# A change to a kernel

A Trainium2 kernel in raw Bass. Each change is traced through the code before it is run; then its result is given, and at the end why.

## The inputs

From the reference program:

~~~python
D_MODEL = 2048
BATCH = 1
SEQ = 256
DEPTH = 2
MEM_TOKENS = 256
EPS = 1e-6
ROPE_THETA = 10000.0
Q_BLOCK = 128
MLA_HEADS = D_MODEL // 256
QK_NOPE_DIM = 128
QK_ROPE_DIM = 64
QK_HEAD_DIM = QK_NOPE_DIM + QK_ROPE_DIM
V_HEAD_DIM = 128
Q_LORA_RANK = D_MODEL // 4
KV_LORA_RANK = D_MODEL // 8
MLA_WIDTH = MLA_HEADS * V_HEAD_DIM
CONV_WIDTH = D_MODEL // 4
CONV_K = 3
MEM_HEADS = 4
MEM_HEAD_DIM = D_MODEL // 16
MEM_WIDTH = MEM_HEADS * MEM_HEAD_DIM
MIX_WIDTH = MLA_WIDTH + CONV_WIDTH + MEM_WIDTH
IN_SPLITS = (Q_LORA_RANK, KV_LORA_RANK, QK_ROPE_DIM, CONV_WIDTH, CONV_WIDTH, CONV_WIDTH, MEM_WIDTH, MIX_WIDTH)
IN_COLS = Q_LORA_RANK + KV_LORA_RANK + QK_ROPE_DIM + 3 * CONV_WIDTH + MEM_WIDTH + MIX_WIDTH
DEPTH_2 = 1
GRID_W = 64
CTX_LEN = 256
N_MIXERS = 3
N_MOD = 6
MLP_HIDDEN = 4 * D_MODEL
NORM_EPS = 1e-6
FNET_GROUPS = 8
FNET_GROUP_DIM = D_MODEL // FNET_GROUPS
HGRN_EXPAND = 128
HGRN_HEADS = D_MODEL // HGRN_EXPAND
HGRN_DK = HGRN_EXPAND
HGRN_CHUNK = 16
def setup_inputs(seed=0):
    out = dict(first_inputs(seed))
    for name, value in second_inputs(seed + 1).items():
        if name != "x":
            out[name + "_2"] = value
    return out
def setup_inputs(seed=0):
    import zlib
    import numpy as np
    out = dict(_drawn_inputs(seed))
    spreads = {}
    factors = {'q_norm_g': 8.0, 'kv_norm_g': 8.0, 'mem_norm_g': 8.0, 'b_mod_2': 6.4, 'norm_g_2': 4.31}
    for name, (base, spread) in spreads.items():
        noise = np.random.default_rng([zlib.crc32(name.encode()), seed]).standard_normal(out[name].shape)
        drawn = base * np.exp(spread * noise) if base else spread * noise
        out[name] = __import__('jax').numpy.asarray(drawn.astype(out[name].dtype))
    for name, factor in factors.items():
        out[name] = (out[name] * factor).astype(out[name].dtype)
    return out
~~~

## The kernel

This version passes the check below. Parts that the changes do not touch are left out, as marked.

~~~python
from contextlib import ExitStack
import concourse.bass as bass
from concourse import mybir
F32 = mybir.dt.float32
F32R = mybir.dt.float32r
I32 = mybir.dt.int32
BF16 = mybir.dt.bfloat16
ALU = mybir.AluOpType
ACT = mybir.ActivationFunctionType
AX_X = mybir.AxisListType.X
P = 128
D = 2048
SEQ = 256
MT = SEQ // P
KT = D // P
DEPTH = 2
HEADS, NOPE, ROPE, VD = 8, 128, 64, 128
QHEAD = NOPE + ROPE
QL, KVL = 512, 256
QLT, KVT = QL // P, KVL // P
CW = 512
CT = CW // P
MH = 4
MIX = HEADS * VD + CW + MH * P
FF = 4 * D
EPS = 1e-6
NMOD = 6
MODCOLS = NMOD * D
C_Q = 0
C_KV = C_Q + QL
C_GB = C_KV + KVL + ROPE
C_GC = C_GB + CW
C_XIN = C_GC + CW
C_QM = C_XIN + CW
C_GATE = C_QM + MH * P
UNITW = 2048
RAW = 4
HIR = 4
CREDIT = 8
AHEAD = 3
LO_POOL = 4
GROUPS = (
# ... lines 43 to 48 left out
NG = len(GROUPS)
UNIT_AT = [sum(g[3] for g in GROUPS[:i]) for i in range(NG + 1)]
LU = UNIT_AT[-1]
LH = 2 * LU
H_AT = [2 * u for u in UNIT_AT]
G_OF = {name: i for i, name in reversed(list(enumerate(g[0] for g in GROUPS)))}
assert LU % RAW == 0 and LH % HIR == 0 and NG % 2 == 1
def acc_of(g):
    return (g + 1) % 2
def group_of(s):
    return max(g for g in range(NG) if H_AT[g] <= s)
ACT_READS = [0, 0] + [g for g in range(1, NG) if GROUPS[g][0] not in ("xin", "gb")]
DVE_READS = [g for g in range(NG) if GROUPS[g][0] in ("uq", "xin", "gb", "gate", "wo")]
ACC_CREDIT = 2
MK_END = H_AT[1] - 2
READS_ACT, READS_DVE = len(ACT_READS), len(DVE_READS)
MU = 96
MCH = MU // 8
MRING = 3
MOD_LEAD = 4
def mod_unit(s):
    return MOD_AT.index(s) if s in MOD_AT else None
GATE_PART = (2, 0, 1, 3)
QK_AT = [59 + 3 * h for h in range(HEADS)] + [84 + 3 * h for h in range(MH)]
NH = HEADS + MH
PT_LAG, PV_LAG = 4, 6
SUM_LAG, ROT_LAG, ROW_LAG, HI_LAG = 2, 4, 7, 8
C_CONV = 2 * KT + QLT + KVT
G_CONST = C_CONV + 3 * CT + 10
MOD_AT = [s for s in range(H_AT[1], LH) if not H_AT[G_OF["uq"]] <= s < H_AT[G_OF["xin"]] + 2][:MU]
X_AT = 0
X_T_AT = 8
LAT_AT = (H_AT[G_OF["gc"] - 1], H_AT[G_OF["gc"]] + 1)
M3_BUSY = [q + PV_LAG for q in QK_AT] + [LAT_AT[1] + ROW_LAG]
MOD_T_AT = [min(t for t in range(MOD_AT[8 * c + 7] + 6, LH) if t - 1 not in M3_BUSY) for c in range(MCH)]
MEM_AT = {f: 4 * (f // 4 - 1) + f % 4 // 2 for f in range(4, KT)}
MEM_HEAD = {f: LH - 10 + 2 * f for f in range(4)}
ENDED = {H_AT[g + 1]: g for g in range(NG)}
PI = 3.1415925
INV_TURN = 0.15915494309189535
ROUNDER = 12582912.0
TURN_PARTS = (6.28125, 0.001934051513671875, 1.255422830581665e-06, 2.430840251310684e-10)
def half_of(s):
    g = GROUPS[group_of(s)]
    return g[2] * g[4] // 2
def build_program(nc, x, memt, positions, small, w_in, w_uq, w_ukv, w_mk, w_mv, w_o, post_g,
                  consts, rope_c, dft, cvec, bmod, ng2, w_mod, w_fnet, w_mlp_in, w_mlp_out, out):
    scratch = nc.dram_tensor("mod_rows", [2 * KT, P], F32).ap()
    ctx = ExitStack()
    with ctx:
        origin = nc.sbuf_base + (-nc.sbuf_base) % 64
        def at(name, shape, kb, dt=F32):
            return nc.alloc_sbuf_tensor_at(name, shape, dt, offset=origin + int(kb * 1024))
        def sem(name):
            return ctx.enter_context(nc.semaphore(name))
# ... lines 104 to 110 left out
        X = at("X", [P, MT, D], 112)
        A = 128
# ... lines 113 to 118 left out
        U = at("U", [P, CT, SEQ + 2], A + 6)
        junk = at("junk", [P, D], A, BF16)
        memr = at("memr", [P, 2, 4, SEQ], A + 4)
        rows = at("rows", [2 * KT, P], A)
        O = at("O", [P, KT, SEQ], A + 12)
        qpe = at("qpe", [P, HEADS // 2, SEQ], A + 28)
        kn = at("kn", [P, HEADS, SEQ], A + 32)
        kpe = at("kpe", [P, SEQ], A + 40)
        V = at("V", [P, MT, HEADS * VD], A + 41)
        mkT = at("mkT", [P, MH, SEQ], A + 49)
        mv = at("mv", [P, MT, MH * P], A + 53)
        cosT = at("cosT", [P, SEQ], A + 57)
        sinT = at("sinT", [P, SEQ], A + 58)
        swap = at("swap", [P, SEQ], A + 59)
# ... lines 133 to 138 left out
        msq = at("msq", [P, KT, SEQ], 32)
        diag = at("diag", [P, MT, P], A + 12)
        csx = at("csx", [P, MT, 2 * SEQ], A + 14)
        otok = at("otok", [P, MT, D], A + 12)
        memh = at("memh", [P, 8, SEQ], A + 28, F32R)
        meml = at("meml", [P, 8, SEQ], A + 36, F32R)
        post = at("post", [P, D], A + 44)
        gate = at("gate", [P, CT, SEQ], A + 6)
        AB = at("AB", [P, KT, SEQ], 32)
        pq = at("pq", [P, 2, 2, SEQ], 48)
        mix = at("mix", [P, 2, 2, SEQ], 52)
        rowb = [at(f"rowb{i}", [P, D], A + 44 + 8 * i) for i in range(2)]
        rel = at("rel", [P, CT, SEQ], A + 28)
        sqr = at("sqr", [P, CT, SEQ], A + 32)
        vtmp = at("vtmp", [P, 4, SEQ], A + 36)
        fin = [at(f"fin{i}", [P, D], A + 36 + 8 * i) for i in range(2)]
        modw = [at(f"modw{i}", [P, 1024], A + 61 + 4 * i) for i in range(MRING)]
        cs = at("cs", [P, MT, 2 * SEQ], A + 61)
        modacc = at("modacc", [P, 2, 512], A + 73)
# ... lines 158 to 163 left out
        R = at("R", [P, 2 * KT], m + 1.4375)
# ... lines 165 to 167 left out
        cv = at("cv", [P, 3 * KT], m + 1.75)
        ropev = at("ropev", [P, 2], m + 1.9375)
        sc = at("sc", [P, 64], m + 1.96875)
        SS, MS, RS = 0, 4, 8
        LS, LM, LR = 12, 16, 20
        NM, RSUM, RINV = 24, 28, 32
        PS = 36
        OS, OM, OR = 44, 46, 48
        POW, EPSC, MX = 50, 52, 54
        modS = at("modS", [P, 4 * MCH], m + 2.25)
        assert origin + (m + 2.4375) * 1024 <= nc.sbuf_top
        acc = [ctx.enter_context(nc.psum_tensor(f"acc{i}", [P, 1024], F32)) for i in range(2)]
        M = [ctx.enter_context(nc.psum_tensor(f"M{i}", [P, 512], F32)) for i in range(4)]
        MODCOL = 480
# ... lines 182 to 184 left out
        acc_act, acc_dve = sem("acc_act"), sem("acc_dve")
# ... lines 186 to 188 left out
        vec_in, rope_in, c_in, dft_in = map(sem, ("vec_in", "rope_in", "c_in", "dft_in"))
        ones_set, pow_set = sem("ones_set"), sem("pow_set")
        rope_step, ang_ready, sin_ready, c_exp, c_ready = map(sem, ("rope_step", "ang_ready", "sin_ready", "c_exp", "c_ready"))
# ... lines 192 to 194 left out
        mem_sq, mem_add, mem_sum, mem_ss, mem_rstd, mem_rot, mem_T, mem_row, mem_xn, mem_hi, mem_lo = map(sem, (
            "mem_sq", "mem_add", "mem_sum", "mem_ss", "mem_rstd", "mem_rot", "mem_T", "mem_row", "mem_xn", "mem_hi", "mem_lo"))
        x_ss, x_rstd, x_diag, x_T, x_hi, x_lo = map(sem, ("x_ss", "x_rstd", "x_diag", "x_T", "x_hi", "x_lo"))
        residual_done = sem("residual_done")
        LN = ("raw", "sq", "sum", "ss", "rstd", "rot", "row", "val", "hi", "lo")
# ... lines 200 to 205 left out
        row_sq, o_ss, o_rstd, x_new, zero_set = map(sem, ("row_sq", "o_ss", "o_rstd", "x_new", "zero_set"))
        mod_in = [sem(f"mod_in{i}") for i in range(MRING)]
        mod_used, mod_step, mod_T, mod_out, mod_done = map(sem, ("mod_used", "mod_step", "mod_T", "mod_out", "mod_done"))
        r_ready, r_T, rows_ready, rows_out = map(sem, ("r_ready", "r_T", "rows_ready", "rows_out"))
        row_in = [sem(f"row_in{i}") for i in range(2)]
        csx_ready, ab_ps, ab_out, ab_val, f_ps, f_pq, f_mix, f_hi, f_lo = map(sem, (
            "csx_ready", "ab_ps", "ab_out", "ab_val", "f_ps", "f_pq", "f_mix", "f_hi", "f_lo"))
        x2_T, x2_val, x2_hi, x2_lo = map(sem, ("x2_T", "x2_val", "x2_hi", "x2_lo"))
        m_rel, m_sq, m_hi, m_lo = map(sem, ("m_rel", "m_sq", "m_hi", "m_lo"))
        fin_dve, fin_pool = sem("fin_dve"), sem("fin_pool")
        stored = sem("stored")
        FN_H, ML_H = DEPTH * LH, DEPTH * LH + 32
        LO0 = DEPTH * (LH - LH // LO_POOL)
        ACT0 = DEPTH * READS_ACT + ACC_CREDIT
        DVE0 = DEPTH * READS_DVE + ACC_CREDIT
        DVE1 = DVE0 + 4 + 1
        def load_unit(sp, base, u, dst, src):
            sp.wait_ge(half_used, base + 2 * (u - RAW) + 2 + CREDIT)
            sp.dma_start(dst, src).then_inc(raw_in[u % RAW], 16)
        def weight_rows(w, k0, nk, c0, n):
            return w[k0 * P:(k0 + nk) * P, c0:c0 + n].rearrange("(k p) n -> p k n", p=P)
        def slot(u, nk, n):
            return raw[u % RAW][:, 0:nk * n].rearrange("p (k n) -> p k n", k=nk)
        def split_hi(act, base, s, n):
            u = s // 2
            act.wait_ge(raw_in[u % RAW], 2 * base + 16 * (u // RAW + 1))
            act.wait_ge(half_used, base + s - HIR + 1 + CREDIT)
            nc.scalar.activation(whi[s % HIR][:, 0:n], raw[u % RAW][:, (s % 2) * n:(s % 2) * n + n],
                                 ACT.Copy).then_inc(hi_ready, 1)
        def split_lo(engine, unit, base, s, n, done):
            u = s // 2
            engine.wait_ge(hi_ready, base + s + 1)
            part = slice((s % 2) * n, (s % 2) * n + n)
            unit.tensor_tensor(wlo[u % RAW][:, part], raw[u % RAW][:, part],
                               whi[s % HIR][:, 0:n].bitcast(F32), ALU.subtract).then_inc(done, 1)
        def of_pool(s):
            return s % LO_POOL == LO_POOL - 1
        def mm(o, a, b, start, stop):
            return nc.tensor.matmul(o, a, b, start=start, stop=stop, skip_group_check=True)
        def halves(s, width, nk):
            n = nk * width
            hi = whi[s % HIR][:, 0:n].rearrange("p (k n) -> p k n", n=width)
            lo = wlo[s // 2 % RAW][:, (s % 2) * n:(s % 2) * n + n].rearrange("p (k n) -> p k n", n=width)
            return hi, lo
        def fm_half(s, ps, act_in, cols, k0, nk, first, last, width):
            hi, lo = halves(s, width, nk)
            ah, al = act_in
            for kk in range(nk):
                k = k0 + kk
                for t, col in enumerate(cols):
                    o = ps[:, t * SEQ:(t + 1) * SEQ]
                    mm(o, col(hi[:, kk, :]), ah[:, k, :], first and kk == 0 and t % 2 == 0, False)
                    mm(o, col(hi[:, kk, :]), al[:, k, :], False, False)
                    w = mm(o, col(lo[:, kk, :]), ah[:, k, :], False, last and kk == nk - 1)
            return w
        def tm_half(s, ps, act_in, k0, nk, first, last, width):
            hi, lo = halves(s, width, nk)
            ah, al = act_in
            for kk in range(nk):
                k = k0 + kk
                for t in range(MT):
                    o = ps[:, t * width:(t + 1) * width]
                    tok = slice(t * P, (t + 1) * P)
                    mm(o, ah[:, k, tok], hi[:, kk, :], first and kk == 0, False)
                    mm(o, ah[:, k, tok], lo[:, kk, :], False, False)
                    w = mm(o, al[:, k, tok], hi[:, kk, :], False, last and kk == nk - 1)
            return w
        def ukv_half(s, ps, k, first, last):
            hi, lo = halves(s, 512, 1)
            fm_half(s, ps, (kvh, kvl), [lambda w: w[:, 0:NOPE], lambda w: w[:, 256:256 + NOPE]], k, 1, first, last, 512)
            def vcols(w):
                return w[:, 0, :].rearrange("p (h c) -> p h c", h=2)[:, :, NOPE:NOPE + VD]
            for t in range(MT):
                o = ps[:, 512 + t * SEQ:512 + (t + 1) * SEQ].rearrange("p (h c) -> p h c", h=2)
                tok = slice(t * P, (t + 1) * P)
                mm(o, kvh[:, k, tok], vcols(hi), first and t == 0, False)
                mm(o, kvh[:, k, tok], vcols(lo), False, False)
                w = mm(o, kvl[:, k, tok], vcols(hi), False, last)
            return w
        four = [lambda w, t=t: w[:, t * P:(t + 1) * P] for t in range(4)]
        def normed_T(f):
            for t in range(MT):
                w = mm(M[f % 4][:, t * P:(t + 1) * P], X[:, t, f * P:(f + 1) * P], diag[:, t, :], t == 0, t == MT - 1)
            return w
        block = ctx.enter_context(nc.Block())
        @block.sync
        def _(sp):
# ... lines 293 to 296 left out
                def load_mem(b):
                    sp.dma_start(memr[:, b % 2, :, :], memt[4 * b:4 * b + 4].rearrange("k p n -> p k n")).then_inc(memr_in[b % 2], 16)
                def of_layer(w):
                    return w[bass.ds(l, 1)].rearrange("a k n -> (a k) n")
                w_mod_l = w_mod.rearrange("k (l n) -> l k n", l=DEPTH)[bass.ds(l, 1)].rearrange("a k n -> (a k) n")
                def load_mods(u):
                    for s in (2 * u - MOD_LEAD, 2 * u - MOD_LEAD + 1):
                        j = mod_unit(s)
                        if j is not None:
                            sp.wait_ge(mod_used, l * MU + j + 1)
                            sp.dma_start(modw[j % MRING][:, :].rearrange("p (k n) -> p k n", k=2),
                                         weight_rows(w_mod_l, 2 * (j % 8), 2, 512 * (j // 8), 512)).then_inc(mod_in[j % MRING], 16)
# ... lines 309 to 359 left out
                        u = 4 * n + i
                        load_unit(sp, ML_H + 64 * q, u, slot(u, 4, 512),
                                  weight_rows(w1 if n < 4 else w2, 4 * i, 4, 512 * (n % 4), 512))
            for t in range(MT):
                sp.wait_ge(residual_done, 2 * DEPTH + 4 + t + 1)
                sp.dma_start(out[t * P:(t + 1) * P, :], X[:, t, :]).then_inc(stored, 16)
            sp.wait_ge(stored, 32)
        @block.gpsimd
        def _(pool):
            nc.gpsimd.memset(ones[:, :], 1.0).then_inc(ones_set, 1)
            nc.gpsimd.memset(sc[:, POW:POW + 2], -0.5).then_inc(pow_set, 1)
            nc.gpsimd.memset(sc[:, EPSC:EPSC + 2], EPS).then_inc(pow_set, 1)
            nc.gpsimd.memset(otok[:, :, :], 0.0).then_inc(zero_set, 1)
            pool.wait_ge(pow_set, 2)
            def rstd(s0, m0, r0, step, done):
                nc.gpsimd.tensor_tensor(sc[:, m0:m0 + 2], sc[:, s0:s0 + 2], sc[:, EPSC:EPSC + 2], ALU.add).then_inc(pool_step, 1)
                pool.wait_ge(pool_step, step)
                nc.gpsimd.tensor_tensor(sc[:, r0:r0 + 2], sc[:, m0:m0 + 2], sc[:, POW:POW + 2], ALU.pow).then_inc(done, 1)
            pool.wait_ge(mem_ss, 1)
            rstd(SS, MS, RS, 1, mem_rstd)
            pool.wait_ge(mem_row, 1)
            for f in range(8):
                nc.gpsimd.tensor_tensor(memr[:, f // 4, f % 4, :], memx[:, f, :], mrow[:, :], ALU.mult).then_inc(mem_xn, 1)
            with pool.Fori(0, DEPTH) as l:
                def norm_mem(b, n):
                    pool.wait_ge(memr_in[b % 2], 32 * l + 16 * n)
                    for i in range(4):
                        own = memr[:, b % 2, i, :]
                        nc.gpsimd.tensor_tensor(own, own, mrow[:, :], ALU.mult).then_inc(mem_xn, 1)
                for s in range(LH):
                    if s == 0:
                        pool.wait_ge(o_ss, l + 1)
                        rstd(OS, OM, OR, l * 4 + 2, o_rstd)
                    if of_pool(s + AHEAD):
                        split_lo(pool, nc.gpsimd, l * LH, s + AHEAD, half_of(s + AHEAD), lo_pool)
                    if s == 0:
                        norm_mem(2, 1)
                    if s == 2:
                        norm_mem(3, 1)
                    if s == X_AT + 4:
                        pool.wait_ge(x_ss, l + 1)
                        rstd(SS + 2, MS + 2, RS + 2, l * 4 + 3, x_rstd)
                    for i in range(2):
                        if s == LAT_AT[i] + SUM_LAG + 1:
                            pool.wait_ge(lat[i]["ss"], l + 1)
                            rstd(LS + 2 * i, LM + 2 * i, LR + 2 * i, l * 4 + 4 + i, lat[i]["rstd"])
                    if s == MEM_HEAD[0] - 4:
                        norm_mem(0, 2)
                        norm_mem(1, 2)
            n = DEPTH * 4 + 1
            for i in range(2):
                pool.wait_ge(o_ss, DEPTH + 1 + i)
                rstd(OS, OM, OR, n + 2 * i + 1, o_rstd)
                pool.wait_ge(x_ss, DEPTH + 1 + i)
                rstd(SS + 2, MS + 2, RS + 2, n + 2 * i + 2, x_rstd)
            for f in range(KT):
                pool.wait_ge(x2_hi, f + 1)
                nc.gpsimd.tensor_tensor(Hlo[:, f, :], vtmp[:, f % 4, :], Hhi[:, f, :].bitcast(F32), ALU.subtract).then_inc(x2_lo, 1)
            pool.wait_ge(row_in[1], 16)
            pool.wait_ge(acc_dve, DVE1 + 16)
            nc.gpsimd.tensor_tensor(fin[1][:, :], otok[:, 1, :], rowb[1][:, :], ALU.mult).then_inc(fin_pool, 1)
            pool.wait_ge(o_ss, DEPTH + 3)
            rstd(OS, OM, OR, n + 5, o_rstd)
        @block.scalar
        def _(act):
            def squares(src, c, at_step, done, ready=None, ready_at=0):
                for t in range(MT):
                    act.wait_ge(sq_step, at_step + t + 1)
                    if ready is not None:
                        act.wait_ge(ready, ready_at + t + 1)
                    w = nc.scalar.activation(junk[:, :], src[:, t, :], ACT.Square, scale=D ** -0.5, accum_out=sc[:, c + t:c + t + 1])
                    w.then_inc(sq_step, 1)
                act.wait_ge(sq_step, at_step + MT + 1)
                act.sem_inc(done, 1)
            def flat(ap):
                return ap.rearrange("p h n -> p (h n)")
            def row_squares(a, n):
                for t in range(MT):
                    q = junk[:, t * 512 + 1024 * (n % 2):(t + 1) * 512 + 1024 * (n % 2)]
                    w = nc.scalar.activation(q, a[:, t * 512:(t + 1) * 512], ACT.Square, scale=D ** -0.5,
                                             accum_out=sc[:, PS + 4 * t + n:PS + 4 * t + n + 1])
                    w.then_inc(row_sq, 1)
            def round_mem(base, of_layer, f):
                act.wait_ge(mem_xn, of_layer + f + 1)
                if f >= 8:
                    act.wait_ge(half_used, base + 4 * (f // 4 - 2) + 3 + f % 4 // 2 + CREDIT)
                nc.scalar.activation(memh[:, f % 8, :], memr[:, f // 4 % 2, f % 4, :], ACT.Copy,
                                     scale=gs[:, KT + f:KT + f + 1]).then_inc(mem_hi, 1)
            act.dma_start(ropev[:, :], rope_c).then_inc(rope_in, 16)
            act.dma_start(pos[:, :], positions.partition_broadcast(P)).then_inc(rope_in, 16)
            act.dma_start(ident[:, :], consts).then_inc(ident_in, 16)
            act.dma_start(cv[:, 0:KT], cvec).then_inc(c_in, 16)
            act.dma_start(modT[:, :], bmod).then_inc(vec_in, 16)
            act.dma_start(ngs[:, :], ng2).then_inc(vec_in, 16)
            act.sem_inc(sq_step, 1)
            act.wait_ge(ang_ready, 1)
            nc.scalar.activation(swap[:, :], sinT[:, :], ACT.Sin).then_inc(sin_ready, 1)
            nc.scalar.activation(kpe[:, :], cosT[:, :], ACT.Sin).then_inc(sin_ready, 1)
            act.wait_ge(c_in, 16)
            nc.scalar.activation(cv[:, KT:2 * KT], cv[:, 0:KT], ACT.Exp, scale=-1.0).then_inc(c_exp, 1)
            for b in range(4):
                act.wait_ge(mem_in[b], 16)
                four_tiles = slice(4 * b, 4 * b + 4)
                nc.scalar.activation(flat(msq[:, four_tiles, :]), flat(memx[:, four_tiles, :]), ACT.Square).then_inc(mem_sq, 1)
            act.dma_start(X[:, :, :], x.rearrange("(t p) d -> p t d", p=P)).then_inc(x_in, 16)
            act.sem_inc(acc_act, ACC_CREDIT)
# ... lines 466 to 469 left out
            act.wait_ge(small_in, 16)
            for f in range(4):
                round_mem(0, 0, f)
            with act.Fori(0, DEPTH) as l:
                base = l * LH
                for s in range(LH + 1):
                    if s < LH:
# ... lines 477 to 556 left out
                    if name == "qmem":
                        nc.scalar.activation(flat(O[:, HEADS + CT:, :]), a[:, :], ACT.Copy).then_inc(acc_act, 1)
                    if name == "gate":
                        if i:
                            act.wait_ge(y_lo, l * 4 + i)
                        nc.scalar.activation(flat(gate[:, :, :]), a[:, :], ACT.Tanh, scale=0.5).then_inc(g_tanh, 1)
                        act.wait_ge(g_tanh, l * 4 + i + 1)
                        act.sem_inc(acc_act, 1)
                    if name == "wo":
                        row_squares(a, i)
                        act.wait_ge(row_sq, 2 * (4 * l + i) + 2)
                        act.sem_inc(acc_act, 1)
                    for i in range(4):
                        if s == H_AT[G_OF["gate"] + i + 1] + 2:
                            act.wait_ge(y_val, l * 4 + i + 1)
                            part = GATE_PART[i]
                            nc.scalar.activation(Yhi[:, 4 * part:4 * part + 4, :], gate[:, :, :], ACT.Copy).then_inc(y_hi, 1)
                    for h in range(NH):
                        b = h % 2
# ... lines 576 to 580 left out
                            w.then_inc(P_ready, 1)
            act.wait_ge(r_T, 1)
            nc.scalar.activation(rows[:, :], M[0][0:2 * KT, 0:P], ACT.Copy).then_inc(rows_ready, 1)
            act.wait_ge(rows_out, 16)
            squares(X, SS + 2, DEPTH * 2, x_ss, x_new, DEPTH * 2)
            for g in range(KT // 2):
                act.wait_ge(ab_ps, g + 1)
# ... lines 588 to 590 left out
            for g in range(KT // 2 + 2):
                if g < KT // 2:
                    act.wait_ge(f_ps, g + 1)
                    if g >= 2:
                        act.wait_ge(f_mix, g - 1)
                    nc.scalar.activation(flat(pq[:, g % 2, :, :]), M[g % 4][:, :], ACT.Copy).then_inc(f_pq, 1)
                if g >= 2:
                    act.wait_ge(f_mix, g - 1)
                    nc.scalar.activation(Hhi[:, 2 * g - 4:2 * g - 2, :], mix[:, g % 2, :, :], ACT.Copy).then_inc(f_hi, 1)
            for s in range(33):
                if s < 32:
                    split_hi(act, FN_H, s + AHEAD, 1024)
                if s and s % 8 == 0:
                    act.wait_ge(half_used, FN_H + s + CREDIT)
                    row_squares(acc[(s // 8 - 1) % 2], s // 8 - 1)
                    act.wait_ge(row_sq, 2 * (4 * DEPTH + s // 8 - 1) + 2)
                    act.sem_inc(acc_act, 1)
            squares(X, SS + 2, 2 + DEPTH * 2, x_ss, x_new, DEPTH * 2 + 2)
# ... lines 609 to 611 left out
            def mlp_round(q, ahead):
                base = ML_H + 64 * q
                for s in range(64):
                    if s + AHEAD < ahead:
                        split_hi(act, base, s + AHEAD, 1024)
                    if s in (8, 16, 24, 32):
                        j = s // 8 - 1
                        act.wait_ge(half_used, base + s + CREDIT)
                        nc.scalar.activation(flat(rel[:, :, :]), acc[j % 2][:, :], ACT.Relu).then_inc(m_rel, 1)
                        act.wait_ge(m_sq, 4 * q + j + 1)
                        nc.scalar.activation(Yhi[:, 4 * j:4 * j + 4, :], sqr[:, :, :], ACT.Copy).then_inc(m_hi, 1)
            with act.Fori(0, 3) as q:
                mlp_round(q, 64 + AHEAD)
            mlp_round(3, 64)
            act.wait_ge(acc_dve, DVE1 + 16)
            squares(otok, OS, 4 + DEPTH * 2, o_ss)
        @block.vector
        def _(dve):
            def flat(ap):
                return ap.rearrange("p h n -> p (h n)")
            def tt(o, a, b, op):
                return nc.vector.tensor_tensor(o, a, b, op)
            def step(ins, n):
                ins.then_inc(rope_step, 1)
                dve.wait_ge(rope_step, n)
# ... lines 637 to 643 left out
            n = 5 + len(TURN_PARTS)
            step(nc.vector.tensor_scalar(sinT[:, :], sinT[:, :], -PI, PI, ALU.max, ALU.min), n)
            nc.vector.tensor_scalar(cosT[:, :], sinT[:, :], 0.5, None, ALU.mult).then_inc(ang_ready, 1)
            dve.wait_ge(sin_ready, 2)
            nc.vector.tensor_scalar(sinT[:, :], swap[:, :], ropev[:, 1:2], None, ALU.mult)
            step(tt(cosT[:, :], kpe[:, :], kpe[:, :], ALU.mult), n + 1)
            step(nc.vector.tensor_scalar(cosT[:, :], cosT[:, :], -2.0, 1.0, ALU.mult, ALU.add), n + 2)
            dve.wait_ge(c_exp, 1)
            step(nc.vector.tensor_scalar(cv[:, KT:2 * KT], cv[:, KT:2 * KT], 1.0, None, ALU.add), n + 3)
            step(nc.vector.reciprocal(cv[:, 2 * KT:], cv[:, KT:2 * KT]), n + 4)
            step(tt(cv[:, 2 * KT:], cv[:, 2 * KT:], cv[:, 0:KT], ALU.mult), n + 5)
            for i in range(3):
                dve.wait_ge(mem_sq, i + 2)
                if i:
                    dve.wait_ge(mem_add, i)
                tt(flat(msq[:, 0:4, :]), flat(msq[:, 0:4, :]), flat(msq[:, 4 * i + 4:4 * i + 8, :]), ALU.add).then_inc(mem_add, 1)
            for i, n in ((3, 2), (4, 1)):
                dve.wait_ge(mem_add, i)
                tt(flat(msq[:, 0:n, :]), flat(msq[:, 0:n, :]), flat(msq[:, n:2 * n, :]), ALU.add).then_inc(mem_add, 1)
            split_lo(dve, nc.vector, 0, 0, 1024, lo_ready)
            dve.wait_ge(mem_sum, 1)
            nc.vector.tensor_scalar(sc[:, SS:SS + 2], M[0][:, 0:2], 1.0 / D, None, ALU.mult).then_inc(mem_ss, 1)
            split_lo(dve, nc.vector, 0, 1, 1024, lo_ready)
            dve.wait_ge(mem_rstd, 1)
# ... lines 668 to 674 left out
            def residual(src, n):
                for t in range(MT):
                    nc.vector.scalar_tensor_tensor(X[:, t, :], src[t], sc[:, OR + t:OR + t + 1], X[:, t, :],
                                                   ALU.mult, ALU.add).then_inc(x_new, 1)
                for t in range(MT):
                    dve.wait_ge(x_new, 2 * n + t + 1)
                    dve.sem_inc(residual_done, 1)
            def x_diagonal():
                for t in range(MT):
                    w = nc.vector.tensor_scalar(diag[:, t, :], ident[:, :], sc[:, RS + 2 + t:RS + 3 + t], None, ALU.mult)
                w.then_inc(x_diag, 1)
            rows_of = [otok[:, t, :] for t in range(MT)]
            def scaled_rows(a, gain, n):
                for t in range(MT):
                    w = tt(otok[:, t, n * 512:(n + 1) * 512], a[:, t * 512:(t + 1) * 512], gain[:, n * 512:(n + 1) * 512], ALU.mult)
                return w
            def row_sums():
                return nc.vector.tensor_reduce(sc[:, OS:OS + 2], sc[:, PS:PS + 8].rearrange("p (t n) -> p t n", t=MT), AX_X, ALU.add)
            def mem_rest(of_layer, f):
                dve.wait_ge(mem_hi, of_layer + f + 1)
                nc.vector.scalar_tensor_tensor(meml[:, f % 8, :], memr[:, f // 4 % 2, f % 4, :], gs[:, KT + f:KT + f + 1],
                                               memh[:, f % 8, :].bitcast(F32), ALU.mult, ALU.subtract).then_inc(mem_lo, 1)
            for f in range(4):
                mem_rest(0, f)
            nc.vector.memset(sc[:, PS:PS + 8], 0.0).then_inc(zero_set, 1)
            dve.wait_ge(zero_set, 2)
            dve.wait_ge(vec_in, 32)
            dve.wait_ge(x_in, 16)
            with dve.Fori(0, DEPTH) as l:
                base = l * LH
                dve.wait_ge(acc_act, l * READS_ACT + ACC_CREDIT)
                row_sums().then_inc(o_ss, 1)
                for s in range(LH + 1):
                    if s < LH and not of_pool(s + AHEAD):
# ... lines 709 to 831 left out
                    for i in range(4):
# ... lines 833 to 840 left out
                        if s == e + 1:
                            dve.wait_ge(acc_dve, l * READS_DVE + 7 + i + ACC_CREDIT)
                            dve.wait_ge(o_out, l * NH + sum(q + PV_LAG <= e for q in QK_AT))
                            nc.vector.scalar_tensor_tensor(flat(gate[:, :, :]), flat(gate[:, :, :]), 0.5, flat(O[:, own, :]),
                                                           ALU.mult, ALU.mult).then_inc(y_val, 1)
                        if s == e + 2:
                            dve.wait_ge(y_hi, n)
                            tt(Ylo[:, own, :], gate[:, :, :], Yhi[:, own, :].bitcast(F32), ALU.subtract).then_inc(y_lo, 1)
                    if name == "wo":
                        dve.wait_ge(acc_act, l * READS_ACT + sum(r <= g for r in ACT_READS) + ACC_CREDIT)
                        dve.wait_ge(post_in, 16 * l + 16)
                        scaled_rows(a, post, g - G_OF[name]).then_inc(acc_dve, 1)
            dve.wait_ge(acc_act, ACT0)
            row_sums().then_inc(o_ss, 1)
            dve.wait_ge(mod_done, DEPTH)
            def mod(i):
                return modT[:, i * KT:(i + 1) * KT]
            def ng(i):
                return ngs[:, i * KT:(i + 1) * KT]
# ... lines 860 to 875 left out
            for g in range(KT // 2 + 2):
# ... lines 877 to 880 left out
                if g < KT // 2:
# ... lines 882 to 887 left out
                    tt(pair[:, :, 1:P], even, odd, ALU.subtract)
                    tt(pair[:, :, SEQ - 1:P:-1], even, odd, ALU.add).then_inc(f_mix, 1)
            for s in range(33):
                if s < 32:
                    split_lo(dve, nc.vector, FN_H, s + AHEAD, 1024, lo_ready)
                if s and s % 8 == 0:
                    i = s // 8 - 1
                    if i == 0:
                        dve.wait_ge(row_in[0], 16)
                    dve.wait_ge(acc_act, ACT0 + i + 1)
                    scaled_rows(acc[i % 2], rowb[0], i).then_inc(acc_dve, 1)
            row_sums().then_inc(o_ss, 1)
            dve.wait_ge(o_rstd, DEPTH + 2)
            dve.wait_ge(acc_dve, DVE0 + 4)
            residual(rows_of, DEPTH + 1)
            dve.wait_ge(x_rstd, DEPTH + 2)
            x_diagonal()
            for f in range(KT):
# ... lines 906 to 908 left out
                nc.vector.tensor_scalar(vtmp[:, f % 4, :], M[f % 4][:, 0:SEQ], A2[:, f:f + 1], modT[:, 3 * KT + f:3 * KT + f + 1],
                                        ALU.mult, ALU.add).then_inc(x2_val, 1)
            nc.vector.memset(otok[:, :, :], 0.0).then_inc(acc_dve, 1)
            def mlp_round(q, ahead):
                base = ML_H + 64 * q
                for s in range(65):
                    if s < 64 and s + AHEAD < ahead:
                        split_lo(dve, nc.vector, base, s + AHEAD, 1024, lo_ready)
                    if s in (8, 16, 24, 32):
                        j = s // 8 - 1
                        n = 4 * q + j + 1
                        dve.wait_ge(m_rel, n)
                        tt(flat(sqr[:, :, :]), flat(rel[:, :, :]), flat(rel[:, :, :]), ALU.mult).then_inc(m_sq, 1)
                        dve.wait_ge(m_hi, n)
                        tt(Ylo[:, 4 * j:4 * j + 4, :], sqr[:, :, :], Yhi[:, 4 * j:4 * j + 4, :].bitcast(F32),
                           ALU.subtract).then_inc(m_lo, 1)
                    if s in (40, 48, 56, 64):
                        j = s // 8 - 5
                        dve.wait_ge(half_used, base + s + CREDIT)
                        dve.wait_ge(acc_dve, DVE1 + 4 * q)
                        part = otok[:, :, j * 512:(j + 1) * 512]
                        tt(part, acc[j % 2][:, :].rearrange("p (t n) -> p t n", t=MT), part, ALU.add).then_inc(acc_dve, 1)
            with dve.Fori(0, 3) as q:
                mlp_round(q, 64 + AHEAD)
            mlp_round(3, 64)
            dve.wait_ge(row_in[1], 16)
            dve.wait_ge(acc_dve, DVE1 + 16)
            tt(fin[0][:, :], otok[:, 0, :], rowb[1][:, :], ALU.mult).then_inc(fin_dve, 1)
            dve.wait_ge(fin_dve, 1)
            dve.wait_ge(fin_pool, 1)
            dve.wait_ge(o_rstd, DEPTH + 3)
            residual([fin[0][:, :], fin[1][:, :]], DEPTH + 2)
        @block.tensor
        def _(pe):
            pe.sem_inc(half_used, CREDIT)
            pe.wait_ge(ident_in, 16)
            pe.wait_ge(ones_set, 1)
            pe.wait_ge(mem_add, 5)
            for t in range(MT):
                i = mm(M[0][:, t:t + 1], msq[:, 0, t * P:(t + 1) * P], ones[:, 0:1], True, True)
# ... lines 949 to 955 left out
                def mod_sums_read(s):
                    c = sum(t <= s for t in MOD_T_AT)
                    if c:
                        pe.wait_ge(mod_out, l * MCH + c)
                def wait_lo(s):
                    if of_pool(s):
                        pe.wait_ge(lo_pool, l * (LH // LO_POOL) + s // LO_POOL + 1)
                    else:
                        pe.wait_ge(lo_ready, l * (LH - LH // LO_POOL) + s + 1 - (s + 1) // LO_POOL)
# ... lines 965 to 1152 left out
def kernel(**inputs):
# ... lines 1154 to 1157 left out
    def fm(v):
        return np.ascontiguousarray(np.moveaxis(v.reshape(*v.shape[:-1], -1, P), -1, -2))
# ... lines 1160 to 1163 left out
    half = ROPE // 2
    freq = np.float32(1.0) / (10000.0 ** (np.arange(0, ROPE, 2) / ROPE)).astype(np.float32)
    sign = np.tile(np.repeat(np.array([-1.0, 1.0], np.float32), half), 2)
    rope_c = np.stack([np.tile(freq, P // half), sign], axis=1).astype(np.float32)
    turn = 2.0 * np.pi * (np.outer(np.arange(SEQ), np.arange(SEQ)) % SEQ) / SEQ
    dft = np.concatenate([np.cos(turn), np.sin(turn)], axis=1).astype(np.float32)
    uq = a["w_uq"].reshape(DEPTH, QL, HEADS // 2, 2, QHEAD)
    uq = np.concatenate([uq[..., :NOPE].reshape(DEPTH, QL, HEADS // 2, 2 * NOPE),
                         uq[..., NOPE:].reshape(DEPTH, QL, HEADS // 2, 2 * ROPE)], axis=3).reshape(DEPTH, QL, HEADS * QHEAD)
# ... lines 1173 to 1183 left out
    aps = {k: nc.dram_tensor(f"in_{k}", v.shape, mybir.dt.from_np(v.dtype), kind="ExternalInput").ap() for k, v in arrays.items()}
    out = nc.dram_tensor("out_0", [SEQ, D], F32, kind="ExternalOutput").ap()
# ... lines 1186 to 1189 left out
~~~

## The check

Each version is built for the chip and then run in the instruction-level simulator with its race detector on. The run must end, and the outputs must be finite and agree with the reference within bounds. A version can fail by a data race, a semaphore race, a deadlock, NaN or inf, wrong values, a read of memory that it has not written, or a refusal by the build. The simulator fills memory that was never written with NaN and refuses most reads of bytes that still belong to an earlier tile. The race detector takes semaphore waits and drains, with what follows from them, as order. Queue order serves between TensorE's matmuls and transposes, except in the row-tile case below; on another engine it does not order a compute instruction's write after an earlier compute instruction's read, whatever the distance. It also counts as data races, when nothing orders them, two engines on one PSUM bank and 32-partition quadrant, reads included; two matmuls from different row tiles of one tiling mode into one bank and quadrant; and two Pool instructions in which different Q7 cores both read or both write the same 16 partitions, the cores being counted from each operand's start partition. A wait on an engine's compute instruction covers its earlier compute instructions. Most reads of SBUF or PSUM bytes last written under another tensor's name are refused, padding included.

## Change 1, to the kernel above

~~~diff
--- before.py
+++ after.py
@@ -75,7 +75,9 @@
 SUM_LAG, ROT_LAG, ROW_LAG, HI_LAG = 2, 4, 7, 8
 C_CONV = 2 * KT + QLT + KVT
 G_CONST = C_CONV + 3 * CT + 10
-MOD_AT = [s for s in range(H_AT[1], LH) if not H_AT[G_OF["uq"]] <= s < H_AT[G_OF["xin"]] + 2][:MU]
+MOD_AT = [s for s in range(H_AT[1] - 4, LH - 6) if not H_AT[G_OF["uq"]] <= s < H_AT[G_OF["xin"]] + 2
+          and s - 1 not in H_AT[G_OF["gate"] + 1:G_OF["gate"] + 5] and s - 2 not in H_AT[G_OF["gate"] + 1:G_OF["gate"] + 5]][:MU]
+assert len(MOD_AT) == MU
 X_AT = 0
 X_T_AT = 8
 LAT_AT = (H_AT[G_OF["gc"] - 1], H_AT[G_OF["gc"]] + 1)
@@ -119,7 +121,7 @@
         U = at("U", [P, CT, SEQ + 2], A + 6)
         junk = at("junk", [P, D], A, BF16)
         memr = at("memr", [P, 2, 4, SEQ], A + 4)
-        rows = at("rows", [2 * KT, P], A)
+        rows = at("rows", [2 * KT, P], A + 10)
         O = at("O", [P, KT, SEQ], A + 12)
         qpe = at("qpe", [P, HEADS // 2, SEQ], A + 28)
         kn = at("kn", [P, HEADS, SEQ], A + 32)
@@ -151,7 +153,7 @@
         rel = at("rel", [P, CT, SEQ], A + 28)
         sqr = at("sqr", [P, CT, SEQ], A + 32)
         vtmp = at("vtmp", [P, 4, SEQ], A + 36)
-        fin = [at(f"fin{i}", [P, D], A + 36 + 8 * i) for i in range(2)]
+        fin = at("fin", [P, MT, D], A + 36)
         modw = [at(f"modw{i}", [P, 1024], A + 61 + 4 * i) for i in range(MRING)]
         cs = at("cs", [P, MT, 2 * SEQ], A + 61)
         modacc = at("modacc", [P, 2, 512], A + 73)
@@ -212,7 +214,7 @@
             "csx_ready", "ab_ps", "ab_out", "ab_val", "f_ps", "f_pq", "f_mix", "f_hi", "f_lo"))
         x2_T, x2_val, x2_hi, x2_lo = map(sem, ("x2_T", "x2_val", "x2_hi", "x2_lo"))
         m_rel, m_sq, m_hi, m_lo = map(sem, ("m_rel", "m_sq", "m_hi", "m_lo"))
-        fin_dve, fin_pool = sem("fin_dve"), sem("fin_pool")
+        fin_step = sem("fin_step")
         stored = sem("stored")
         FN_H, ML_H = DEPTH * LH, DEPTH * LH + 32
         LO0 = DEPTH * (LH - LH // LO_POOL)
@@ -360,10 +362,11 @@
                         u = 4 * n + i
                         load_unit(sp, ML_H + 64 * q, u, slot(u, 4, 512),
                                   weight_rows(w1 if n < 4 else w2, 4 * i, 4, 512 * (n % 4), 512))
-            for t in range(MT):
-                sp.wait_ge(residual_done, 2 * DEPTH + 4 + t + 1)
-                sp.dma_start(out[t * P:(t + 1) * P, :], X[:, t, :]).then_inc(stored, 16)
-            sp.wait_ge(stored, 32)
+            for i in range(2 * MT):
+                sp.wait_ge(x_new, 2 * DEPTH + 4 + i + 1)
+                t, c = i // 2, slice(i % 2 * (D // 2), (i % 2 + 1) * (D // 2))
+                sp.dma_start(out[t * P:(t + 1) * P, c], X[:, t, c]).then_inc(stored, 16)
+            sp.wait_ge(stored, 32 * MT)
         @block.gpsimd
         def _(pool):
             nc.gpsimd.memset(ones[:, :], 1.0).then_inc(ones_set, 1)
@@ -415,9 +418,6 @@
             for f in range(KT):
                 pool.wait_ge(x2_hi, f + 1)
                 nc.gpsimd.tensor_tensor(Hlo[:, f, :], vtmp[:, f % 4, :], Hhi[:, f, :].bitcast(F32), ALU.subtract).then_inc(x2_lo, 1)
-            pool.wait_ge(row_in[1], 16)
-            pool.wait_ge(acc_dve, DVE1 + 16)
-            nc.gpsimd.tensor_tensor(fin[1][:, :], otok[:, 1, :], rowb[1][:, :], ALU.mult).then_inc(fin_pool, 1)
             pool.wait_ge(o_ss, DEPTH + 3)
             rstd(OS, OM, OR, n + 5, o_rstd)
         @block.scalar
@@ -433,10 +433,10 @@
                 act.sem_inc(done, 1)
             def flat(ap):
                 return ap.rearrange("p h n -> p (h n)")
-            def row_squares(a, n):
+            def row_squares(tiles, n):
                 for t in range(MT):
                     q = junk[:, t * 512 + 1024 * (n % 2):(t + 1) * 512 + 1024 * (n % 2)]
-                    w = nc.scalar.activation(q, a[:, t * 512:(t + 1) * 512], ACT.Square, scale=D ** -0.5,
+                    w = nc.scalar.activation(q, tiles[t], ACT.Square, scale=D ** -0.5,
                                              accum_out=sc[:, PS + 4 * t + n:PS + 4 * t + n + 1])
                     w.then_inc(row_sq, 1)
             def round_mem(base, of_layer, f):
@@ -452,11 +452,6 @@
             act.dma_start(modT[:, :], bmod).then_inc(vec_in, 16)
             act.dma_start(ngs[:, :], ng2).then_inc(vec_in, 16)
             act.sem_inc(sq_step, 1)
-            act.wait_ge(ang_ready, 1)
-            nc.scalar.activation(swap[:, :], sinT[:, :], ACT.Sin).then_inc(sin_ready, 1)
-            nc.scalar.activation(kpe[:, :], cosT[:, :], ACT.Sin).then_inc(sin_ready, 1)
-            act.wait_ge(c_in, 16)
-            nc.scalar.activation(cv[:, KT:2 * KT], cv[:, 0:KT], ACT.Exp, scale=-1.0).then_inc(c_exp, 1)
             for b in range(4):
                 act.wait_ge(mem_in[b], 16)
                 four_tiles = slice(4 * b, 4 * b + 4)
@@ -470,6 +465,11 @@
             act.wait_ge(small_in, 16)
             for f in range(4):
                 round_mem(0, 0, f)
+            act.wait_ge(ang_ready, 1)
+            nc.scalar.activation(swap[:, :], sinT[:, :], ACT.Sin).then_inc(sin_ready, 1)
+            nc.scalar.activation(kpe[:, :], cosT[:, :], ACT.Sin).then_inc(sin_ready, 1)
+            act.wait_ge(c_in, 16)
+            nc.scalar.activation(cv[:, KT:2 * KT], cv[:, 0:KT], ACT.Exp, scale=-1.0).then_inc(c_exp, 1)
             with act.Fori(0, DEPTH) as l:
                 base = l * LH
                 for s in range(LH + 1):
@@ -563,7 +563,7 @@
                         act.wait_ge(g_tanh, l * 4 + i + 1)
                         act.sem_inc(acc_act, 1)
                     if name == "wo":
-                        row_squares(a, i)
+                        row_squares([a[:, t * 512:(t + 1) * 512] for t in range(MT)], i)
                         act.wait_ge(row_sq, 2 * (4 * l + i) + 2)
                         act.sem_inc(acc_act, 1)
                     for i in range(4):
@@ -581,7 +581,6 @@
                             w.then_inc(P_ready, 1)
             act.wait_ge(r_T, 1)
             nc.scalar.activation(rows[:, :], M[0][0:2 * KT, 0:P], ACT.Copy).then_inc(rows_ready, 1)
-            act.wait_ge(rows_out, 16)
             squares(X, SS + 2, DEPTH * 2, x_ss, x_new, DEPTH * 2)
             for g in range(KT // 2):
                 act.wait_ge(ab_ps, g + 1)
@@ -602,7 +601,7 @@
                     split_hi(act, FN_H, s + AHEAD, 1024)
                 if s and s % 8 == 0:
                     act.wait_ge(half_used, FN_H + s + CREDIT)
-                    row_squares(acc[(s // 8 - 1) % 2], s // 8 - 1)
+                    row_squares([acc[(s // 8 - 1) % 2][:, t * 512:(t + 1) * 512] for t in range(MT)], s // 8 - 1)
                     act.wait_ge(row_sq, 2 * (4 * DEPTH + s // 8 - 1) + 2)
                     act.sem_inc(acc_act, 1)
             squares(X, SS + 2, 2 + DEPTH * 2, x_ss, x_new, DEPTH * 2 + 2)
@@ -614,17 +613,21 @@
                 for s in range(64):
                     if s + AHEAD < ahead:
                         split_hi(act, base, s + AHEAD, 1024)
+                    if ahead == 64 and s in (41, 49, 57):
+                        whole_squares(s // 8 - 5)
                     if s in (8, 16, 24, 32):
                         j = s // 8 - 1
                         act.wait_ge(half_used, base + s + CREDIT)
                         nc.scalar.activation(flat(rel[:, :, :]), acc[j % 2][:, :], ACT.Relu).then_inc(m_rel, 1)
                         act.wait_ge(m_sq, 4 * q + j + 1)
                         nc.scalar.activation(Yhi[:, 4 * j:4 * j + 4, :], sqr[:, :, :], ACT.Copy).then_inc(m_hi, 1)
+            def whole_squares(j):
+                act.wait_ge(acc_dve, DVE1 + 12 + j + 1)
+                row_squares([otok[:, t, j * 512:(j + 1) * 512] for t in range(MT)], j)
             with act.Fori(0, 3) as q:
                 mlp_round(q, 64 + AHEAD)
             mlp_round(3, 64)
-            act.wait_ge(acc_dve, DVE1 + 16)
-            squares(otok, OS, 4 + DEPTH * 2, o_ss)
+            whole_squares(3)
         @block.vector
         def _(dve):
             def flat(ap):
@@ -644,22 +647,14 @@
             n = 5 + len(TURN_PARTS)
             step(nc.vector.tensor_scalar(sinT[:, :], sinT[:, :], -PI, PI, ALU.max, ALU.min), n)
             nc.vector.tensor_scalar(cosT[:, :], sinT[:, :], 0.5, None, ALU.mult).then_inc(ang_ready, 1)
-            dve.wait_ge(sin_ready, 2)
-            nc.vector.tensor_scalar(sinT[:, :], swap[:, :], ropev[:, 1:2], None, ALU.mult)
-            step(tt(cosT[:, :], kpe[:, :], kpe[:, :], ALU.mult), n + 1)
-            step(nc.vector.tensor_scalar(cosT[:, :], cosT[:, :], -2.0, 1.0, ALU.mult, ALU.add), n + 2)
-            dve.wait_ge(c_exp, 1)
-            step(nc.vector.tensor_scalar(cv[:, KT:2 * KT], cv[:, KT:2 * KT], 1.0, None, ALU.add), n + 3)
-            step(nc.vector.reciprocal(cv[:, 2 * KT:], cv[:, KT:2 * KT]), n + 4)
-            step(tt(cv[:, 2 * KT:], cv[:, 2 * KT:], cv[:, 0:KT], ALU.mult), n + 5)
             for i in range(3):
                 dve.wait_ge(mem_sq, i + 2)
                 if i:
                     dve.wait_ge(mem_add, i)
                 tt(flat(msq[:, 0:4, :]), flat(msq[:, 0:4, :]), flat(msq[:, 4 * i + 4:4 * i + 8, :]), ALU.add).then_inc(mem_add, 1)
-            for i, n in ((3, 2), (4, 1)):
+            for i, half in ((3, 2), (4, 1)):
                 dve.wait_ge(mem_add, i)
-                tt(flat(msq[:, 0:n, :]), flat(msq[:, 0:n, :]), flat(msq[:, n:2 * n, :]), ALU.add).then_inc(mem_add, 1)
+                tt(flat(msq[:, 0:half, :]), flat(msq[:, 0:half, :]), flat(msq[:, half:2 * half, :]), ALU.add).then_inc(mem_add, 1)
             split_lo(dve, nc.vector, 0, 0, 1024, lo_ready)
             dve.wait_ge(mem_sum, 1)
             nc.vector.tensor_scalar(sc[:, SS:SS + 2], M[0][:, 0:2], 1.0 / D, None, ALU.mult).then_inc(mem_ss, 1)
@@ -684,8 +679,9 @@
                     w = nc.vector.tensor_scalar(diag[:, t, :], ident[:, :], sc[:, RS + 2 + t:RS + 3 + t], None, ALU.mult)
                 w.then_inc(x_diag, 1)
             rows_of = [otok[:, t, :] for t in range(MT)]
-            def scaled_rows(a, gain, n):
+            def scaled_rows(a, gain, n, squared):
                 for t in range(MT):
+                    dve.wait_ge(row_sq, squared + t + 1)
                     w = tt(otok[:, t, n * 512:(n + 1) * 512], a[:, t * 512:(t + 1) * 512], gain[:, n * 512:(n + 1) * 512], ALU.mult)
                 return w
             def row_sums():
@@ -696,6 +692,14 @@
                                                memh[:, f % 8, :].bitcast(F32), ALU.mult, ALU.subtract).then_inc(mem_lo, 1)
             for f in range(4):
                 mem_rest(0, f)
+            dve.wait_ge(sin_ready, 2)
+            nc.vector.tensor_scalar(sinT[:, :], swap[:, :], ropev[:, 1:2], None, ALU.mult)
+            step(tt(cosT[:, :], kpe[:, :], kpe[:, :], ALU.mult), n + 1)
+            step(nc.vector.tensor_scalar(cosT[:, :], cosT[:, :], -2.0, 1.0, ALU.mult, ALU.add), n + 2)
+            dve.wait_ge(c_exp, 1)
+            step(nc.vector.tensor_scalar(cv[:, KT:2 * KT], cv[:, KT:2 * KT], 1.0, None, ALU.add), n + 3)
+            step(nc.vector.reciprocal(cv[:, 2 * KT:], cv[:, KT:2 * KT]), n + 4)
+            step(tt(cv[:, 2 * KT:], cv[:, 2 * KT:], cv[:, 0:KT], ALU.mult), n + 5)
             nc.vector.memset(sc[:, PS:PS + 8], 0.0).then_inc(zero_set, 1)
             dve.wait_ge(zero_set, 2)
             dve.wait_ge(vec_in, 32)
@@ -847,9 +851,8 @@
                             dve.wait_ge(y_hi, n)
                             tt(Ylo[:, own, :], gate[:, :, :], Yhi[:, own, :].bitcast(F32), ALU.subtract).then_inc(y_lo, 1)
                     if name == "wo":
-                        dve.wait_ge(acc_act, l * READS_ACT + sum(r <= g for r in ACT_READS) + ACC_CREDIT)
                         dve.wait_ge(post_in, 16 * l + 16)
-                        scaled_rows(a, post, g - G_OF[name]).then_inc(acc_dve, 1)
+                        scaled_rows(a, post, g - G_OF[name], 2 * (4 * l + g - G_OF[name])).then_inc(acc_dve, 1)
             dve.wait_ge(acc_act, ACT0)
             row_sums().then_inc(o_ss, 1)
             dve.wait_ge(mod_done, DEPTH)
@@ -894,8 +897,7 @@
                     i = s // 8 - 1
                     if i == 0:
                         dve.wait_ge(row_in[0], 16)
-                    dve.wait_ge(acc_act, ACT0 + i + 1)
-                    scaled_rows(acc[i % 2], rowb[0], i).then_inc(acc_dve, 1)
+                    scaled_rows(acc[i % 2], rowb[0], i, 2 * (4 * DEPTH + i)).then_inc(acc_dve, 1)
             row_sums().then_inc(o_ss, 1)
             dve.wait_ge(o_rstd, DEPTH + 2)
             dve.wait_ge(acc_dve, DVE0 + 4)
@@ -914,6 +916,8 @@
                 for s in range(65):
                     if s < 64 and s + AHEAD < ahead:
                         split_lo(dve, nc.vector, base, s + AHEAD, 1024, lo_ready)
+                    if ahead == 64 and s in (42, 50, 58):
+                        final_gain(s // 8 - 5)
                     if s in (8, 16, 24, 32):
                         j = s // 8 - 1
                         n = 4 * q + j + 1
@@ -928,16 +932,26 @@
                         dve.wait_ge(acc_dve, DVE1 + 4 * q)
                         part = otok[:, :, j * 512:(j + 1) * 512]
                         tt(part, acc[j % 2][:, :].rearrange("p (t n) -> p t n", t=MT), part, ALU.add).then_inc(acc_dve, 1)
+            def final_gain(j):
+                if j == 0:
+                    dve.wait_ge(row_in[1], 16)
+                dve.wait_ge(acc_dve, DVE1 + 12 + j + 1)
+                for t in range(MT):
+                    c = slice(j * 512, (j + 1) * 512)
+                    w = tt(fin[:, t, c], otok[:, t, c], rowb[1][:, c], ALU.mult)
+                w.then_inc(fin_step, 1)
             with dve.Fori(0, 3) as q:
                 mlp_round(q, 64 + AHEAD)
             mlp_round(3, 64)
-            dve.wait_ge(row_in[1], 16)
-            dve.wait_ge(acc_dve, DVE1 + 16)
-            tt(fin[0][:, :], otok[:, 0, :], rowb[1][:, :], ALU.mult).then_inc(fin_dve, 1)
-            dve.wait_ge(fin_dve, 1)
-            dve.wait_ge(fin_pool, 1)
+            final_gain(3)
+            dve.wait_ge(row_sq, 2 * (4 * DEPTH + 4 + 4))
+            row_sums().then_inc(o_ss, 1)
+            dve.wait_ge(fin_step, 4)
             dve.wait_ge(o_rstd, DEPTH + 3)
-            residual([fin[0][:, :], fin[1][:, :]], DEPTH + 2)
+            for t in range(MT):
+                for c in (slice(0, D // 2), slice(D // 2, D)):
+                    nc.vector.scalar_tensor_tensor(X[:, t, c], fin[:, t, c], sc[:, OR + t:OR + t + 1], X[:, t, c],
+                                                   ALU.mult, ALU.add).then_inc(x_new, 1)
         @block.tensor
         def _(pe):
             pe.sem_inc(half_used, CREDIT)
~~~

### Trace

1. Hunks in order.
- `MOD_AT`: new slots and an assert; moves modw loads and `MOD_T_AT`.
- `rows`: from A to A+10.
- `fin`: two tensors become one [P, 2, 2048] at A+36.
- `fin_step` replaces `fin_dve` and `fin_pool`.
- Stores: four half rows, waiting on `x_new`.
- Pool loses its `fin[1]` product.
- `row_squares` takes a list of tiles.
- The Sin and Exp block on ACT, and its DVE counterpart, move after the first `round_mem`/`mem_rest`; a loop variable becomes `half`.
- The `rows_out` wait on ACT is removed.
- `whole_squares` (ACT) and `final_gain` (DVE) enter the last MLP round.
- `scaled_rows` waits on `row_sq` instead of `acc_act`.
- Final `row_sums` and residual are rewritten.

2. `MOD_AT`. `load_mods(u)` serves slots 2u-4 and 2u-3. With u = H_AT[1]/2, the first served slot is H_AT[1]-4, the new start, so a load loop starting at group 1 still serves unit 0. The last slot is at most LH-7, served at u = (LH-3)//2, below LU. Does the earlier start deadlock DVE? A load beside unit u follows a wait on `half_used` for half 2u-7, whose split DVE makes at step 2u-10, before the DVE slot 2u-4. The distance is unchanged. GROUPS is left out, as are the PE and DVE mod bodies, so neither the count of 96 nor use of M[3] around the first `MOD_T_AT` (H_AT[1]+9 instead of +13) can be read directly. A width estimate (16 halves for mk/mv, 8 per 512 input columns, 32 each for gate and wo, about ten for uq and ukv) gives LH near 136: about 124 slots from the start to the bound less six, less about 12 and 8, hence just over 96. That is an estimate only. The `s - 1` and `s - 2` exclusions change only which slots serve a unit.

3. `rows` at A+10 is 512 bytes, A+10 to A+10.5, partitions 0-31. Neighbours: U spans 4·258·4 = 4128 bytes, so its last 32 bytes overlap; `memr` spans A+4 to A+12, so `memr[:, 1, 2, :]` overlaps. U is conv data, not read after the layers in the printed lines. `memr` is the suspicious one: in the last layer Pool runs `norm_mem(1, 2)` at s = LH-14, and ACT's `round_mem` for those tiles belongs to a following layer. Is that Pool write ordered before ACT writes `rows`? At s = LH-4 Pool issues `split_lo` of half LH-1 with `lo_pool`, and PE's `wait_lo(LH-1)` waits for it. A wait on an engine's compute instruction covers its earlier compute instructions. The `r_T` transpose comes later on PE, and ACT waits `r_T`. The DMA into `memr[1]` is covered because Pool waited `memr_in[1]` first. Ordered. `gate` ends at A+10 exactly and `otok` starts at A+12. Lines 113 to 118 are left out.

4. Removed `rows_out` wait. `squares` writes `junk`, A to A+4, while the DMA reads `rows` at A+10; they no longer overlap. The `rows_ready` and `rows_out` order for the DMA itself is untouched.

5. The moved sine block. ACT now performs `round_mem(0..3)` first, which needs `mem_xn`; that chain goes through `mem_row` and `mem_rstd`, and nothing printed in it needs `sin_ready`. DVE's `mem_rest(0..3)` precedes its wait on `sin_ready`, and ACT raises `mem_hi` before Sin. No cycle. Bytes: `kpe` is A+40 to A+41; `meml` is A+36 to A+44, so `meml[:, 4]` is `kpe`. The early `mem_rest` writes tiles 0..3, ending at A+40. Tile 4 is written only in the loop, after DVE's read of `kpe` was waited through `rope_step` n+1. `memh` tiles 0..3 end at A+32. Values: `n` is 5+4 = 9 at the moved steps, and the rename to `half` stops the tree loop from spoiling it; lines 668-674 are not shown. The mod units read `cv` only in the loop, after step n+5.

6. `scaled_rows`. ACT reads columns 0-511 (one 2 KiB bank), raises `row_sq`, then the second bank. DVE waits `squared + t + 1` before touching bank t. For l = 1, i = 2: squared = 2·(4+2) = 12, waits 13 and 14; ACT's own total there is 14. The Trainium skill's PSUM page makes any two engines on one bank × quadrant a collision, reads included; here ACT is always done with the bank DVE reads. For the fnet part squared = 2·(8+i), matching ACT's counts 17 to 24. The following `row_sums` reads all PS columns after the wait for 24, so the removed `acc_act` wait loses nothing.

7. `whole_squares`. Last round, base counts DVE1+12. s = 41, 49, 57 give j = 0, 1, 2, then 3 after the round. At s = 41 ACT has already split half 44, and DVE's sum at s = 40 needs 40 halves, so PE can reach it. `otok` columns j are complete then. Is `junk` rewritten by j = 2 over j = 0 without order? j = 2 waits acc_dve DVE1+15, which follows half 55, whose `hi_ready` comes from ACT at s = 52, after the j = 0 squares. Likewise j = 3 needs half 63, split at s = 60, after s = 49. PS columns were last read by the fnet `row_sums`, earlier on DVE than the waited increment. `junk` was also written during fnet and wo while Y, H and weights were live, so those do not lie under it.

8. `final_gain`. s = 42, 50, 58 give j = 0, 1, 2. `fin` covers A+36 to A+52: `vtmp` (A+36-40) and `rowb[0]` (A+44-52). Pool's last `vtmp` read raises `x2_lo`, on which the MLP matmuls depend, and DVE's sum waits for their `half_used`. The `rowb[0]` reads are covered by DVE's wait for DVE0+4. `rowb[1]` begins at A+52; `rel` and `sqr` end at A+36. Could the `row_in[1]` wait at s = 42 hang? Only if its load were queued after the last MLP units; the printed end of the SP loop goes straight to the stores, so the load lies earlier. Each `fin` byte is written under `fin` before the residual reads it.

9. Tail. `row_sq` total is 16+8+8 = 32 = 2·(8+4+4), matching. `row_sums` raises `o_ss` to DEPTH+3 and Pool's rstd follows; the old OS use was closed by `o_rstd` DEPTH+2, and Pool's wait for `o_ss` DEPTH+3 covers DVE's earlier reads of OR. `fin_step` reaches 4. Residuals before it leave `x_new` at 2·4 = 8; the store waits 9 to 12, in the order t0 left, t0 right, t1 left, t1 right, as DVE writes them. All increments come from DVE in sequence. `stored` ends at 64 = 32·MT. Both functions are defined before their first call, and `ahead == 64` holds only in the last round.

10. Weighing. No printed line breaks order, counts or bytes. The riskiest new access is the ACT write of `rows` over `memr` tile 6, closed by PE's `wait_lo` on Pool's last split before `r_T`. The remaining doubt is the unseen mod schedule on M[3] and the length assert. The forecast is a pass.

Verdict before the run: it passes the check (chance of passing: 77 in 100).

### Result

The version passed the check.

## Why change 1 passed

A near version failed with a data race:

~~~text
RaceCondition: Single-core race (core 0)
READ(cosT_83) without proper synchronization with prior op WRITE(cosT_83) which is DVE instruction #27, but this READ is only synchronized with DVE instructions through #20.
Prior Instruction I-4255 : DVE TensorTensor out=[dt.float32@cosT_83_set:[[256, 128], [1, 256]]] in=[dt.float32@kpe_79_set:[[256, 128], [1, 256]], dt.float32@kpe_79_set:[[256, 128], [1, 256]]] op=AluOpType.mult  update:S[rope_step]++1
[cut]
~~~

From that version to this one:

~~~diff
--- before.py
+++ after.py
@@ -653,7 +653,7 @@
                     dve.wait_ge(mem_add, i)
                 tt(flat(msq[:, 0:4, :]), flat(msq[:, 0:4, :]), flat(msq[:, 4 * i + 4:4 * i + 8, :]), ALU.add).then_inc(mem_add, 1)
-            for i, n in ((3, 2), (4, 1)):
+            for i, half in ((3, 2), (4, 1)):
                 dve.wait_ge(mem_add, i)
-                tt(flat(msq[:, 0:n, :]), flat(msq[:, 0:n, :]), flat(msq[:, n:2 * n, :]), ALU.add).then_inc(mem_add, 1)
+                tt(flat(msq[:, 0:half, :]), flat(msq[:, 0:half, :]), flat(msq[:, half:2 * half, :]), ALU.add).then_inc(mem_add, 1)
             split_lo(dve, nc.vector, 0, 0, 1024, lo_ready)
             dve.wait_ge(mem_sum, 1)
~~~

The change could most easily have broken in the moved sine block, which now stands after the tree-add loop. Its steps take their targets from `n = 5 + len(TURN_PARTS)`, that is 5 + 4 = 9, so `step(tt(cosT[:, :], kpe[:, :], kpe[:, :], ALU.mult), n + 1)` waits for `rope_step` 10. The line that keeps this right is `for i, half in ((3, 2), (4, 1)):`, which leaves `n` alone.

The near version still named that loop variable `n`, so `n` ended as 1. Its moved steps then waited for 2 to 6, values already met, since nine steps had gone before. Its message names the write, `TensorTensor` on `cosT` from `kpe` with `S[rope_step]++1`, and says the read is ordered only through DVE instruction #20 while the write is #27. The message cuts off the reader; likely it is the next line, `cosT * -2.0 + 1.0`.

The rule comes from the message, and the Trainium skill's VectorE page agrees: the automatic DRAIN after every DVE op does not make a same-engine read after a write safe. In the kernel before the change, the sine block stood ahead of the loop, so `n` was still 9 there. The near version on a chip: not run.

The trace in hindsight. The forecast was right. Step 5 decided it: `n` is 9 at the moved steps and the rename "stops the tree loop from spoiling it", exactly what the near run shows.

Step 2 is false in "half 2u-7, whose split DVE makes": for odd u, (2u-7) % 4 is 3, so `of_pool` gives that split to Pool, also at step 2u-10.

Step 2's width estimate and M[3] doubt rested on left-out lines, as did step 8's "so the load lies earlier" and, in part, step 5 (lines between the loop and the moved steps). The pass settles, in the simulator, that the length assert holds, that the mod schedule neither hangs nor races, and that the `row_in[1]` wait is met. The trace named no second fault.

To carry over. When a block whose semaphore targets come from a Python variable is moved below other code in the same function, check that nothing in between rebinds that variable, loop variables included, because a target that became too small can be a value already met, and then it orders nothing new.
